# A change to a kernel

A Trainium2 kernel in Tile. Each change is traced through the code before it is run; then its result is given, and at the end why.

## The inputs

From the reference program:

~~~python
D_MODEL = 1024
BATCH = 1
SEQ = 1024
DEPTH = 2
PLE_DIM = 256
ROPE_THETA = 500000.0
MAX_POS_OFFSET = 4096
A_HEAD_DIM = 64
A_HEADS = D_MODEL // (2 * A_HEAD_DIM)
A_ROT = A_HEAD_DIM // 4
A_PATTERNS = ((128, 1), (512, 4), (2048, 16))
B_HEADS = D_MODEL // 128
B_Q_LORA = 3 * D_MODEL // 8
B_KV_LORA = D_MODEL // 4
B_NOPE = 64
B_ROPE = 32
B_V = 64
C_HEAD_DIM = 64
C_HEADS = D_MODEL // (2 * C_HEAD_DIM)
C_ROT = C_HEAD_DIM // 4
D_FF = 256 * math.ceil(8 * D_MODEL / 3 / 256)
CONV_WIDTH = 3
Q_BLOCK = 128
LN_EPS = 1e-5
RMS_EPS = 1e-6
NEG_INF = -1e30
N_AB = (DEPTH + 1) // 2
N_C = DEPTH // 2
ALPHA = (2 * DEPTH) ** 0.25
BETA = (8 * DEPTH) ** -0.25
A_WIDTH = A_HEADS * A_HEAD_DIM
AB_IN = 3 * A_WIDTH + B_Q_LORA + B_KV_LORA + B_ROPE
AB_MIX = A_WIDTH + B_HEADS * B_V
C_QK = C_HEADS * 2 * C_HEAD_DIM
C_MIX = C_HEADS * 2 * C_HEAD_DIM
kernel_name = "hybrid_dilated_mla_diff_encoder"
~~~

The reference program's inputs, by name, type and shape:

~~~text
x: float32 [1, 1024, 1024]
p: float32 [2, 1, 1024, 256]
positions: int32 [1, 1024]
ab_w_in: float32 [1, 1024, 2208]
ab_q_norm: float32 [1, 384]
ab_w_q_up: float32 [1, 384, 768]
ab_kv_norm: float32 [1, 256]
ab_w_kv_up: float32 [1, 256, 1024]
ab_w_out: float32 [1, 1024, 1024]
c_w_qkv: float32 [1, 1024, 3072]
c_lambda: float32 [1, 4, 64]
c_subln: float32 [1, 128]
c_w_out: float32 [1, 1024, 1024]
ln_mix_g: float32 [2, 1024]
ln_mix_b: float32 [2, 1024]
ffn_w_gate: float32 [2, 1024, 2816]
ffn_w_up: float32 [2, 1024, 2816]
ffn_conv_w: float32 [2, 3, 2816]
ffn_conv_b: float32 [2, 2816]
ffn_w_down: float32 [2, 2816, 1024]
ln_ffn_g: float32 [2, 1024]
ln_ffn_b: float32 [2, 1024]
ple_w_gate: float32 [2, 1024, 1024]
ple_w_proj: float32 [2, 256, 1024]
~~~

## The kernel

This version passes the check below. Parts that the changes do not touch are left out, as marked.

~~~python
import math
from contextlib import ExitStack
import concourse.bass as bass
import concourse.tile as tile
from concourse import bass_utils, mybir
from concourse._compat import with_exitstack
F32 = mybir.dt.float32
F32R = mybir.dt.float32r
I32 = mybir.dt.int32
AF = mybir.ActivationFunctionType
ALU = mybir.AluOpType
AX = mybir.AxisListType
P = 128
NT = 8
NK = 8
NF = 22
# ... lines 17 to 22 left out
PE_SLOTS = ((15, 5, 0), (6, 1, 0))
# ... lines 24 to 26 left out
def tile_hybrid_encoder(
    ctx: ExitStack,
    tc: tile.TileContext,
    x_in: bass.AP,
# ... lines 31 to 51 left out
    w_gate: bass.AP,
    w_up: bass.AP,
# ... lines 54 to 56 left out
    w_pp: bass.AP,
    out: bass.AP,
):
    nc = tc.nc
    cp = ctx.enter_context(tc.tile_pool(name="cp", bufs=1))
    sm = ctx.enter_context(tc.tile_pool(name="sm", bufs=6))
    up = ctx.enter_context(tc.tile_pool(name="up", bufs=N_UNITS))
    ps = ctx.enter_context(tc.tile_pool(name="ps", bufs=2, space=bass.MemoryType.PSUM))
    dr = ctx.enter_context(tc.tile_pool(name="dr", bufs=1, space=bass.MemoryType.DRAM))
    count = [0]
    def nm(s):
        count[0] += 1
        return f"{s}_{count[0]}"
    def unit(s, shape, dt=F32):
        return up.tile(shape, dt, tag="u", name=nm(s))
    def runit(s, shape):
# ... lines 73 to 84 stand in the diff
    def new_region(kb):
        if region[0] is not None:
            region[0].close()
        region[0] = Region(kb)
    def rtile(s, shape, dt=F32R):
        return region[0].tile(s, shape, dt)
    def small(s, shape, dt=F32, bufs=6):
        return sm.tile(shape, dt, tag=s, name=nm(s), bufs=bufs)
    def mid1(s, shape, dt=F32, tag="nat"):
        return sm.tile(shape, dt, tag=tag, name=nm(s), bufs=3 if tag == "nat" else 2)
    def mid2(s, shape, dt=F32):
        return sm.tile(shape, dt, tag="mid2", name=nm(s), bufs=4)
    def big(s, shape, dt=F32):
        return sm.tile(shape, dt, tag="big", name=nm(s), bufs=1)
    def bank(s):
        return ps.tile([P, 512], F32, tag="b", name=nm(s), bufs=4)
    def banks2(s):
        return ps.tile([P, 1024], F32, tag="s", name=nm(s), bufs=2)
# ... lines 103 to 110 left out
    def lo_part(lo, src, hi):
        nc.vector.tensor_tensor(lo, src, f32(hi), op=ALU.subtract)
    def split(raw, h, l, hi=None, lo=None):
        if hi is nc.scalar:
            nc.scalar.copy(h, raw)
        else:
            pool_copy(h, raw)
        (lo or nc.vector).tensor_tensor(l, raw, f32(h), op=ALU.subtract)
    def load_split(dram, shape, s, make=runit, hi=None, lo=None):
        r = region[0].raw(s + "r", shape)
        nc.sync.dma_start(out=r, in_=dram)
        h, l = make(s + "h", shape), make(s + "l", shape)
        split(r, h, l, hi, lo)
# ... lines 124 to 142 left out
    def rope_tables():
# ... lines 144 to 157 left out
        c2 = 1.9350051879882812e-3
        c3 = two_pi - c1 - c2
        res = []
        for quarter, shift in ((0.0, 0.0), (0.25, math.pi / 2)):
            k = mid2("k", shp)
# ... lines 163 to 165 left out
            nc.vector.tensor_scalar(k, k, big_c, None, op0=ALU.subtract)
            for j, c in enumerate((c1, c2, c3)):
# ... lines 168 to 172 left out
            res.append(r)
# ... lines 174 to 181 left out
    def rope(src, dst, c2, s2, n, half):
        shp = [P, n, 2 * half]
        t1 = small("rope1", shp, bufs=2)
        t2 = small("rope2", shp, bufs=2)
        cb = c2.unsqueeze(1).to_broadcast(shp)
        sb = s2.unsqueeze(1).to_broadcast(shp)
        eng = nc.gpsimd
        eng.tensor_tensor(t1, src, cb, op=ALU.mult)
# ... lines 190 to 196 left out
    convt = cp.tile([P, 2, NF, 4], F32, name="convt")
# ... lines 198 to 201 left out
    def constants():
# ... lines 203 to 212 left out
        nc.vector.tensor_tensor(neglam, lam2[:, 1:2], lam2[:, 0:1], op=ALU.subtract)
        nc.vector.tensor_scalar(neglam, neglam, LAM_INIT, None, op0=ALU.subtract)
    mix = [dr.tile([NK, P, 1024], F32, name=f"mix{i}") for i in range(2)]
    pes = [dr.tile([NT, P, 1024], F32, name=f"pes{i}") for i in range(2)]
    xres = dr.tile([NT, P, 1024], F32, name="xres")
    xmid = [dr.tile([NT, P, 1024], F32, name=f"xmid{i}") for i in range(2)]
    gated = [dr.tile([NF, P, 1024], F32, name=f"gated{i}") for i in range(2)]
    def transposed(xn, put):
        for b in range(2):
            pt = blocks(bank("xt"))
            for j in range(4):
                k = 4 * b + j
                transpose(pt[:, j, :], xn[:, k * P:(k + 1) * P])
            put(b, pt)
    class XTok:
        def __init__(self):
            self.h, self.l, self.raw = [None] * NT, [None] * NT, {}
        def put(self, t, xn):
            self.h[t] = runit("xth", [P, NK, P])
            self.l[t] = runit("xtl", [P, NK, P])
            def put(b, pt):
                h, l = self.h[t][:, 4 * b:4 * b + 4, :], self.l[t][:, 4 * b:4 * b + 4, :]
                nc.scalar.copy(h, pt)
                lo_part(l, pt, h)
            transposed(xn, put)
        def begin(self, t, blk):
            raw = unit("x0r", [P, NK, P])
            self.h[t], self.l[t] = runit("xth", [P, NK, P]), runit("xtl", [P, NK, P])
            blk.w = []
            for i in range(4):
                ks = slice(2 * i, 2 * i + 2)
                nc.sync.dma_start(out=raw[:, ks], in_=xT_in[t, :, ks])
                blk.load_part(i, True)
                nc.scalar.copy(self.h[t][:, ks], raw[:, ks])
                lo_part(self.l[t][:, ks], raw[:, ks], self.h[t][:, ks])
        def load(self, t):
            self.raw[t] = unit("x0r", [P, NK, P])
            nc.sync.dma_start(out=self.raw[t], in_=xT_in[t])
        def split(self, t):
            self.h[t], self.l[t] = runit("xth", [P, NK, P]), runit("xtl", [P, NK, P])
            raw = self.raw.pop(t)
            nc.scalar.copy(self.h[t], raw)
            lo_part(self.l[t], raw, self.h[t])
        def tok(self, k, t):
            return self.h[t][:, k, :], self.l[t][:, k, :]
    def add(o, a, b, op=ALU.add, eng=None):
        (eng or nc.vector).tensor_tensor(f32(o), f32(a), f32(b), op=op)
    def split_value(v, h, l, hi=None):
        if hi is nc.gpsimd:
            pool_copy(h, v)
        else:
            nc.scalar.copy(h, v)
        lo_part(l, v, h)
    class XSeven:
        def __init__(self):
            self.h, self.l, self.t2 = {}, {}, None
        def make(self, name, n=2):
            for x in (self.h, self.l):
                x.setdefault(name, []).extend(runit("x" + name, [P, 2, 512]) for _ in range(n))
        def put(self, t, xn):
            if t == 0:
                self.make("b00")
                self.make("b10")
            if t == 4:
                self.make("t1")
                self.make("b11")
                self.t2 = [unit("t2", [P, 2, 512]) for _ in range(2)]
            if t >= 4:
                t1 = mid2("t1", [P, 4, P])
            def put(b, pt):
                for j in range(2):
                    src, at = pt[:, 2 * j:2 * j + 2, :], (slice(None), slice(None), tk(t))
                    if t < 4 or b == 1:
                        name = ("b00" if b == 0 else "b10") if t < 4 else "b11"
                        h, l = self.h[name][j][at], self.l[name][j][at]
                        nc.scalar.copy(h, src)
                        lo_part(l, src, h)
                    v = t1[:, 2 * j:2 * j + 2, :] if t >= 4 else None
                    if t >= 4 and b == 0:
                        add(v, src, self.h["b00"][j][at], ALU.subtract)
                        add(v, v, self.l["b00"][j][at], ALU.subtract)
                        split_value(v, self.h["t1"][j][at], self.l["t1"][j][at])
# ... lines 295 to 315 stand in the diff
        def __init__(self):
            self.h = [runit("pth", [P, 4, 256]) for _ in range(2)]
            self.l = [runit("ptl", [P, 4, 256]) for _ in range(2)]
        def put(self, t, pr):
            sl = slice((t % 2) * P, (t % 2) * P + P)
            def put(b, pt):
                nc.scalar.copy(self.h[b][:, :, sl], pt)
                lo_part(self.l[b][:, :, sl], pt, self.h[b][:, :, sl])
            transposed(pr, put)
        def terms(self):
            return [(k, self.h[k // 4][:, k % 4, :], self.l[k // 4][:, k % 4, :]) for k in range(NK)]
    class PTA:
        def __init__(self, t):
            self.hf, self.base = t // 4, (t % 4) // 2
            self.h = [runit("pth", [P, 4, 256]), runit("pth", [P, 3, 256])]
# ... lines 331 to 334 left out
        def put(self, t, e):
            sl = slice((t % 2) * P, (t % 2) * P + P)
            lo, n = other_tiles(t)
            for x, first, blk, m in ((0, 0, 0, 4), (1, 4, lo - self.base, n)):
                pt = blocks(bank("xt"))
                for j in range(m):
                    transpose(pt[:, j, :], e[:, (first + j) * P:(first + j + 1) * P])
                h, l = self.h[x][:, blk:blk + m, sl], self.l[x][:, blk:blk + m, sl]
                nc.scalar.copy(h, pt[:, 0:m, :])
                lo_part(l, pt[:, 0:m, :], h)
# ... lines 345 to 347 left out
    def other_tiles(t):
        lo, hi = max(t % 4 - 1, 0), min(t % 4 + 1, 3)
        return lo, hi - lo + 1
    def exp_rows(dst, s, negmax, l):
        nc.scalar.activation(dst, s, AF.Exp, bias=negmax, scale=1.0, accum_out=l)
    def av_pair(vat, odd, pt, oT, q4):
        po = bank("av")[:, 0:256]
        terms = pt.terms()
        for n, (k, h, l) in enumerate(terms):
            nc.tensor.matmul(po, lhsT=vat(k), rhs=h, start=n == 0, stop=False)
            nc.tensor.matmul(po, lhsT=vat(k), rhs=l, start=False, stop=n == len(terms) - 1)
        m, c = (slice(64, 128), slice(0, 64)) if odd else (slice(0, 64), slice(64, 128))
        tmp = mid1("avt", [P, 256], tag="avt")
        nc.scalar.copy(tmp[m, :], po[c, :])
        nc.vector.tensor_tensor(oT[m, q4 * 256:q4 * 256 + 256], po[m, :], tmp[m, :], op=ALU.add)
    class Plan:
        def __init__(self):
            self.at = {}
        def add(self, slot, place, *steps):
            self.at.setdefault((slot, place), []).extend(steps)
        def spread(self, steps, first, last):
            n = last - first + 1
            for j, step in enumerate(steps):
                self.add(first + j * n // len(steps), "mid", step)
        def run(self, slot, place):
            for step in self.at.get((slot, place), ()):
                step()
    def pipeline(items, plan):
        n = len(items)
        items[0].prep()
        items[1].prep()
        items[2].prep()
        plan.run(-1, "first")
        items[0].a()
        plan.run(-1, "last")
        pending = None
        for i in range(n):
            plan.run(i, "first")
            if i + 1 < n:
                items[i + 1].a()
            if i + 3 < n:
                items[i + 3].prep()
            plan.run(i, "mid")
            if pending is not None:
                pending.c()
                pending = None
            items[i].b()
            if items[i].t % 2 == 1:
                pending = items[i]
            plan.run(i, "last")
        pending.c()
    class Block64:
        def __init__(self, xt, wdram, is_a):
            self.xt, self.wdram, self.is_a = xt, wdram, is_a
# ... lines 402 to 404 left out
        def load(self, idle=False):
            self.w = []
            for i in range(4):
                self.load_part(i, idle or self.is_a)
        def load_part(self, i, idle):
            if idle:
                hi, lo = nc.gpsimd if i % 2 else nc.scalar, nc.vector
            else:
                hi, lo = nc.gpsimd, nc.gpsimd if i else nc.vector
# ... lines 414 to 420 left out
        def project(self, t, lag=1):
# ... lines 422 to 428 left out
            for k in range(NK):
                xh, xl = self.xt.tok(k, t)
                wh, wl = self.w[k // 2]
# ... lines 432 to 475 left out
    class ItemA:
# ... lines 477 to 509 left out
        def c(self):
            if self.j == 0 and self.t == 1:
                self.st["oT"] = unit("oT", [P, 1024])
            oT = self.st["oT"]
# ... lines 514 to 517 left out
    class BlockB:
# ... lines 519 to 523 left out
        def steps(self):
            out = []
            if self.pr % 2 == 0:
                out += [self.g.load] + [lambda t=t: self.g.project(t) for t in range(NT)]
            out.append(self.load)
            out += [lambda t=t: self.project(t) for t in range(NT)]
            return out
        def load(self):
            self.w = self.cT.gain_split(w_kvup[self.pr], [P, 2, 256], 3, "wk")
# ... lines 533 to 562 left out
    class GroupB:
# ... lines 564 to 566 left out
        def load(self):
            self.w = (self.cT.gain_split(w_qup[self.g, :, 0:2, :], [P, 2, 384], 0, "wq")
                      + self.cT.gain_split(w_qup[self.g, :, 2:3, :], [P, 1, 384], 2, "wq"))
# ... lines 570 to 608 left out
    class Latent:
# ... lines 610 to 629 left out
        def load(self, n, dram):
            self.w = [load_split(dram[:, 2 * i:2 * i + 2, :], [P, 2, n], "wb", rtile, nc.gpsimd if i % 2 else nc.scalar) for i in range(4)]
        def steps(self):
            out = [lambda t=t: self.project(t, 384) for t in range(NT)]
            out += [lambda: self.load(288, w_ckv)]
            out += [lambda t=t: self.project(t, 288) for t in range(NT)]
            out += [self.turn]
            return out
        def project(self, t, n):
# ... lines 639 to 645 left out
            for k in range(NK):
                xh, xl = self.xt.tok(k, t)
                wh, wl = self.w[k // 2]
# ... lines 649 to 673 left out
    class ItemC:
# ... lines 675 to 696 left out
        def c(self):
            oT = self.st["oT"]
# ... lines 699 to 758 left out
    def last_plan(plan, i, first, end):
        w, wp, pp = [], [], []
        def load():
            new_region(4)
            for k in range(2):
                wp.append(load_split(w_pp[i, k], [P, 1024], "wp", rtile))
                pp.append(load_split(pT_in[i, :, k, :], [P, 1024], "pp", rtile if k == 0 else runit))
# ... lines 766 to 776 left out
        mid, late, hold = PE_SLOTS[i]
        plan.add(first - 1, "mid", load)
        for t in range(NT):
            for n in range(2):
                j = 2 * t + n
                slot = end if j >= 16 - hold else first + j * mid // (16 - hold)
                plan.add(slot, "mid", lambda t=t, n=n: project(t, n))
        for k in range(NK):
            plan.add(first + late + k * (end - first - late) // NK, "mid", lambda k=k: weight(k))
        mt = MixTiles(i)
        plan.add(end - MT_SLOT[i], "mid", lambda: mt.seven(0))
        return w, mt
    def mixer_ab(xt):
        mask = big("mask", [P, 1664])
        st = {}
        last = {}
        def sink(i):
            def f(oT):
                if i < 7:
                    nc.sync.dma_start(out=mix[0][i], in_=oT)
                last["oT"] = oT
            return f
        ablk = [Block64(xt, w_a[i], True) for i in range(4)]
        new_region(3)
        xt.begin(0, ablk[0])
        for t in range(1, 4):
            xt.load(t)
        xt.split(1)
        rope_tables()
        for t in range(NT):
            if t + 4 < NT:
                xt.load(t + 4)
# ... lines 809 to 812 left out
            if t + 2 < NT:
                xt.split(t + 2)
            ablk[0].project(t, 2)
        ablk[0].keys(NT - 2)
        cT = Latent(xt)
        grp = [GroupB(cT, g) for g in range(2)]
        bblk = [BlockB(cT, grp[i // 2], i) for i in range(4)]
        items, plan = [], Plan()
        for i in range(4):
            sti = {"sink": sink(i)}
            items += [ItemA(ablk[i], j, t, mask, sti) for j in range(2) for t in range(NT)]
            if i < 3:
                ablk[i + 1].plan(plan, 16 * i - 1, 2)
            else:
                plan.add(16 * i - 1, "mid", lambda: cT.load(384, w_cq))
                plan.spread(cT.steps() + bblk[0].steps(), 16 * i, 16 * i + 13)
                plan.add(16 * i + 14, "mid", lambda: bblk[0].keys(NT - 1))
        for i in range(4):
            sti = {"sink": sink(4 + i)}
            items += [ItemB(bblk[i], j, t, sti) for j in range(2) for t in range(NT)]
            if i < 3:
                plan.spread(bblk[i + 1].steps(), 64 + 16 * i, 64 + 16 * i + 13)
                plan.add(64 + 16 * i + 14, "mid", lambda i=i: bblk[i + 1].keys(NT - 1))
            else:
                w, mt = last_plan(plan, 0, 112, 127)
        plan.add(-1, "first", lambda: ablk[0].keys(NT - 1))
        plan.add(-1, "last", lambda: ablk[1].load(True), lambda: ablk[1].project(0))
        pipeline(items, plan)
        return w, mt, last["oT"]
    def mixer_c(xt, late):
        new_region(3)
        oT2 = big("oT2", [P, 2, 1024])
        last = {}
        def sink(i):
            def f(oT):
                if i < 7:
                    nc.sync.dma_start(out=mix[1][i], in_=oT)
                last["oT"] = oT
            return f
        blk = [Block64(xt, w_c[i], False) for i in range(8)]
        blk[0].load(True)
        for t in range(NT):
            blk[0].project(t, 2)
            if t == 1:
                late()
        blk[0].keys(NT - 2)
        items, plan = [], Plan()
        for i in range(8):
            sti = {"sink": sink(i), "oT": oT2[:, i % 2, :] if i < 7 else unit("oT", [P, 1024])}
            items += [ItemC(blk[i], t, sti) for t in range(NT)]
            if i < 7:
                blk[i + 1].plan(plan, 8 * i - 1, 1)
            else:
                w, mt = last_plan(plan, 1, 56, 63)
        plan.add(-1, "first", lambda: blk[0].keys(NT - 1))
# ... lines 868 to 874 stand in the diff
            if t < NT:
                if t not in m:
                    mt.seven(t)
                mt.last(t, oT)
# ... lines 879 to 937 stand in the diff
            if name == "a00":
                s = banks2("pa")
                self.o["a00"], self.two = s[:, 0:512], s[:, 512:1024]
            else:
                self.o[name] = self.two if name == "s2" else bank("pb")
            wh, wl = self.w.h[name], self.w.l[name]
            for k in range(4):
                xh, xl = self.xt.tok(self.X[name], k)
                mm3(self.o[name], wh[:, k, :], wl[:, k, :], xh, xl, k == 0, k == 3)
        def read(self):
            def plus(o, a, name):
                nc.vector.tensor_tensor(o, a, self.o[name], op=ALU.add)
# ... lines 950 to 956 stand in the diff
                if name == "m":
                    self.m = mid2("m", [P, 512])
                    nc.scalar.copy(self.m, self.o["a00"])
                elif name == "u2":
                    u = unit("u", [P, 2, 512])
                    self.u2, self.u3 = u[:, 0, :], u[:, 1, :]
                    plus(self.u2, self.m, "s2")
                elif name == "u3":
                    plus(self.u3, self.u2, "s3")
                elif name == "c11":
                    self.c11 = mid2("c11", [P, 512])
# ... lines 968 to 975 stand in the diff
                elif name == "c01":
                    plus(self.u2, self.u2, "s4")
                    self.c01 = self.u2
                had.discard(name)
# ... lines 980 to 991 stand in the diff
                nc.vector.scalar_tensor_tensor(c[:, to:to + n], src, cw[:, j:j + 1], c[:, to:to + n],
# ... lines 993 to 1002 stand in the diff
                if name == "c10":
                    gate(f + nh, 1, pr.c10, pr.c11)
                if name == "c01":
                    gate(f, 0, pr.c00, pr.c01)
            else:
                if name == ("c00" if f else "c01"):
                    times(0, 0, pr.c00)
                if name == "c10":
                    times(1, 0, pr.c10)
                    times(1, 1, pr.c11)
                    spill(1, f + nh)
                if name == "c01":
                    times(0, 1, pr.c01)
                    spill(0, f)
        def finished(n):
            if n >= 0:
# ... lines 1019 to 1073 stand in the diff
        def load(n):
            f = fs[n]
            out = []
            for dram, hi in ((w_down[i, f], nc.gpsimd), (gated[i][f], nc.scalar)):
                v = unit("dr", [P, 1024]) if n < 2 * GRP else region[0].raw("dr", [P, 1024])
                nc.sync.dma_start(out=v, in_=dram)
                h, l = runit("dh", [P, 1024]), runit("dl", [P, 1024])
# ... lines 1081 to 1086 stand in the diff
                    before(t)
                for n in range(2):
                    sl = slice(512 * n, 512 * n + 512)
                    po = bank("pd")
                    for a, (wh, wl, gh, gl) in enumerate(group):
                        mm3(po, gh[:, t * P:(t + 1) * P], gl[:, t * P:(t + 1) * P], wh[:, sl], wl[:, sl],
                            a == 0, a == len(group) - 1)
                    if first:
                        nc.vector.scalar_tensor_tensor(xns[t][:, sl], xns[t][:, sl], ALPHA, po,
# ... lines 1096 to 1108 stand in the diff
            for a in range(n + 2 * GRP, n + 3 * GRP):
                if a < NF:
                    load(a)
            if n + GRP >= NF:
                before = prefetch()
            down([ready.pop(a) for a in range(n, n + GRP)], n == 0, before)
    class Embedding:
        def __init__(self, i, xns, sink):
            self.i, self.xns, self.sink = i, xns, sink
            self.w, self.st, self.rows = [], {}, {}
        def load(self):
            for k in range(NK):
                self.w.append(load_split(w_ple[self.i, k], [P, 1024], "wg", rtile if k < 3 else runit, nc.scalar,
                                         nc.gpsimd if k % 2 else nc.vector))
            self.ln = LN(ln_fg[self.i], ln_fb[self.i])
            def before(t):
                if t == 2:
                    self.stats(0, False)
                if t == 5:
                    self.apply(0)
                if t == 6:
                    self.stats(1, False)
                if t == 7:
                    self.turn(0)
            return before
        def stats(self, t, pin=True):
            if t < NT:
                pe = unit("pe", [P, 1024])
                nc.sync.dma_start(out=pe, in_=pes[self.i][t])
                self.st[t] = (pe,)
                self.rows[t] = self.ln.stats(self.xns[t], pin)
        def apply(self, t):
            if t < NT:
                self.ln.apply(self.xns[t], self.rows.pop(t), True)
# ... lines 1143 to 1145 left out
        def turn(self, t):
            if t < NT:
                tt = XTok()
                tt.put(t, self.xns[t])
                self.st[t] += (tt,)
        def linear(self, t):
            pe, tt = self.st.pop(t)
            xn = self.xns[t]
            sg = unit("sg", [P, 1024])
            pg = banks2("pg")
            for n in range(2):
                sl = slice(512 * n, 512 * n + 512)
                for k in range(NK):
                    xh, xl = tt.tok(k, t)
                    wh, wl = self.w[k]
                    mm3(pg[:, sl], xh, xl, wh[:, sl], wl[:, sl], k == 0, k == NK - 1)
                nc.scalar.activation(sg[:, sl], pg[:, sl], AF.Sigmoid)
                nc.vector.tensor_tensor(sg[:, sl], sg[:, sl], pe[:, sl], op=ALU.mult)
                (nc.vector if t == NT - 1 else nc.gpsimd).tensor_tensor(xn[:, sl], xn[:, sl], sg[:, sl], op=ALU.add)
                if n == 0:
                    self.turn(t + 1)
        def run(self):
            self.apply(1)
            for t in range(NT):
                self.norm(t + 2)
                self.linear(t)
                if t:
                    self.sink(t - 1, self.xns[t - 1])
            return lambda: self.sink(NT - 1, self.xns[NT - 1])
    xt = XTok()
    for i in range(2):
        if i == 0:
            w, mt, oT = mixer_ab(xt)
        else:
# ... lines 1180 to 1186 stand in the diff
                nc.sync.dma_start(out=xres[t], in_=xn)
                xt.put(t, xn)
        else:
# ... lines 1190 to 1196 stand in the diff
    late()
    region[0].close()
_INVF_A = [1.0, 0.193922758102417, 0.03760603070259094, 0.00729266507551074, 0.001414213445968926,
           0.00027424818836152554, 5.3182957344688475e-05, 1.0313385246263351e-05]
_INVF_B = [1.0, 0.44036662578582764, 0.193922758102417, 0.08539710193872452, 0.03760603070259094,
           0.016560440883040428, 0.00729266507551074, 0.0032114461064338684, 0.001414213445968926,
           0.0006227724370546639, 0.00027424818836152554, 0.00012076974235242233, 5.3182957344688475e-05,
           2.3419997887685895e-05, 1.0313385246263351e-05, 4.541670477919979e-06]
def _even_odd(a):
    import numpy as np
    return np.concatenate([a[0::2], a[1::2]], 0)
def _layout(inputs):
    import numpy as np
    g = {k: np.asarray(v) for k, v in inputs.items()}
    a = {}
# ... lines 1212 to 1223 left out
    def ktiles(w):
        return w.reshape(-1, 128, w.shape[-1])
    wi = g["ab_w_in"][0]
    blocks = []
    for pr in range(4):
        s = slice(128 * pr, 128 * pr + 128)
        blocks.append(np.concatenate([wi[:, 0:512][:, s], wi[:, 512:1024][:, s], wi[:, 1024:1536][:, s]], 1))
# ... lines 1231 to 1247 left out
    for n, k in (("w_gate", "ffn_w_gate"), ("w_up", "ffn_w_up")):
        a[n] = g[k].reshape(2, 8, 128, 22, 128).transpose(0, 3, 2, 1, 4)
    cw = np.concatenate([g["ffn_conv_w"], g["ffn_conv_b"][:, None, :]], 1)
    a["conv"] = cw.reshape(2, 4, 22, 128).transpose(3, 0, 2, 1)
# ... lines 1252 to 1254 left out
    return {k: np.ascontiguousarray(v) for k, v in a.items()}
def kernel(**inputs):
# ... lines 1257 to 1262 left out
    for name, a in _layout(inputs).items():
        arrays[f"in_{name}_dram"] = a
        args.append(nc.dram_tensor(f"in_{name}_dram", a.shape, _mybir.dt.from_np(a.dtype), kind="ExternalInput").ap())
    args.append(nc.dram_tensor("out_0_dram", (8, 128, 1024), F32, kind="ExternalOutput").ap())
# ... lines 1267 to 1270 left out
~~~

## The check

Each version is built for the chip and then run in the instruction-level simulator with its race detector on. The run must end, and the outputs must be finite and agree with the reference within bounds. A version can fail by a data race, a semaphore race, a deadlock, NaN or inf, wrong values, a read of memory that it has not written, or a refusal by the build. The simulator fills memory that was never written with NaN and refuses most reads of bytes that still belong to an earlier tile. Tile gives a tile its slot at its first write; tiles of one tag take their slots in the order in which the code first writes them, while other ready work may be reordered; a deadlock over slots is found when the kernel is built.

## Change 1, to the kernel above

~~~diff
--- before.py
+++ after.py
@@ -73,12 +73,12 @@
         return unit(s, shape, F32R)
     class Region:
         def __init__(self, kb):
-            self.cm = tc.tile_pool(name=nm("rg"), bufs={2: 16, 3: 8, 4: 6}[kb])
+            self.cm = tc.tile_pool(name=nm("rg"), bufs=8 if kb == 3 else 6)
             self.pool = self.cm.__enter__()
         def tile(self, s, shape, dt=F32R):
             return self.pool.tile(shape, dt, tag="r", name=nm(s))
-        def raw(self, s, shape):
-            return self.pool.tile(shape, F32, tag="raw", name=nm(s), bufs=2)
+        def raw(self, s, shape, dt=F32):
+            return self.pool.tile(shape, dt, tag="raw", name=nm(s), bufs=2)
         def close(self):
             self.cm.__exit__(None, None, None)
     region = [None]
@@ -295,21 +295,21 @@
                     if t >= 4 and b == 1:
                         add(self.t2[j][at], src, v, ALU.subtract)
             transposed(xn, put)
-        def finish(self):
-            for j in range(2):
-                for n in ("t2", "t3", "t4"):
-                    self.make(n, 1)
-                h, l = ({n: x[j] for n, x in d.items() if len(x) > j} for d in (self.h, self.l))
-                t2 = self.t2[j]
-                t3, t4 = unit("t3", [P, 2, 512]), unit("t4", [P, 2, 512])
-                split_value(t2, h["t2"], l["t2"])
-                add(t3, t2, h["b00"], ALU.subtract)
-                add(t4, h["b10"], t2, ALU.subtract)
-                add(t3, t3, l["b00"], ALU.subtract, nc.gpsimd)
-                add(t4, t4, l["b10"])
+        def finish(self, j, temps):
+            for n in ("t2", "t3", "t4"):
+                self.make(n, 1)
+            h, l = ({n: x[j] for n, x in d.items() if len(x) > j} for d in (self.h, self.l))
+            t2, (t3, t4) = self.t2[j], temps
+            add(t3, t2, h["b00"], ALU.subtract)
+            add(t3, t3, l["b00"], ALU.subtract, nc.gpsimd)
+            add(t4, h["b10"], t2, ALU.subtract)
+            add(t4, t4, l["b10"], ALU.add, nc.gpsimd)
+            split_value(t2, h["t2"], l["t2"])
+            self.t2[j] = None
+            def step():
+                split_value(t3, h["t3"], l["t3"])
                 split_value(t4, h["t4"], l["t4"])
-                split_value(t3, h["t3"], l["t3"])
-            self.t2 = None
+            return step
         def tok(self, name, k):
             return self.h[name][k // 2][:, k % 2, :], self.l[name][k // 2][:, k % 2, :]
     class PT:
@@ -868,7 +868,7 @@
         plan.add(-1, "last", lambda: blk[1].load(True), lambda: blk[1].project(0))
         pipeline(items, plan)
         return w, mt, last["oT"]
-    def out_proj(i, w, mt, oT, xsrc, xt):
+    def out_proj(i, w, mt, oT, xsrc, xt, early):
         ln = LN(ln_mg[i], ln_mb[i])
         xns, m = [], mt.m
         def load(t):
@@ -879,59 +879,65 @@
         def residual(t):
             xns.append(unit("xn", [P, 1024]))
             nc.sync.dma_start(out=xns[t], in_=xsrc[t])
-        def linear(t):
+        def linear(t, beside):
             mh, ml = m.pop(t)
             xr = xns[t]
             for n in range(2):
                 sl = slice(512 * n, 512 * n + 512)
                 po = bank("po")
                 for k in range(NK):
+                    if n == 1 and k == NK // 2:
+                        beside()
                     mm3(po, mh[:, k, :], ml[:, k, :], w[k][0][:, sl], w[k][1][:, sl], k == 0, k == NK - 1)
                 nc.vector.scalar_tensor_tensor(xr[:, sl], xr[:, sl], ALPHA, po, op0=ALU.mult, op1=ALU.add)
         load(0)
         for t in range(NT):
             residual(t)
             load(t + 1)
-            linear(t)
-            if t:
-                xt.put(t - 1, xns[t - 1])
-            ln(xns[t], t == NT - 1)
+            if t == NT - 1:
+                early(0)
+                def beside():
+                    xt.put(t - 1, xns[t - 1])
+                    early(1)
+                linear(t, beside)
+            else:
+                linear(t, lambda: None)
+                if t:
+                    xt.put(t - 1, xns[t - 1])
+            ln(xns[t], t >= NT - 2)
             nc.sync.dma_start(out=xmid[i][t], in_=xns[t])
         return lambda: xt.put(NT - 1, xns[NT - 1])
     class Weights:
         def __init__(self, dram, f):
             self.dram, self.f = dram, f
-            self.r = None
+            self.v, self.h, self.l = {}, {}, {}
         def load(self):
             self.r = [unit("wf", [P, NK, P]) for _ in range(2)]
             for r, f in zip(self.r, (self.f, self.f + NF // 2)):
                 nc.sync.dma_start(out=r, in_=self.dram[f])
-        def steps(self, make=None):
-            def sums():
-                (a00, a01), (a10, a11) = ((r[:, 0:4, :], r[:, 4:8, :]) for r in self.r)
-                if make:
-                    s1, s2, s3, s4 = (make("ws", [P, 4, P], F32) for _ in range(4))
-                else:
-                    s12, s34 = (unit("ws", [P, 2, 4, P]) for _ in range(2))
-                    s1, s2, s3, s4 = s12[:, 0], s12[:, 1], s34[:, 0], s34[:, 1]
-                add(s1, a10, a11, ALU.add, nc.gpsimd)
-                add(s3, a00, a10, ALU.subtract, nc.gpsimd)
-                add(s2, s1, a00, ALU.subtract)
-                add(s4, a01, s2, ALU.subtract)
-                self.v = {"a00": a00, "a01": a01, "a11": a11, "s1": s1, "s2": s2, "s3": s3, "s4": s4}
-                self.h, self.l = {}, {}
-            def part(name, hi):
-                def f():
-                    self.h[name], self.l[name] = rtile("wh", [P, 4, P]), rtile("wl", [P, 4, P])
-                    split_value(self.v[name], self.h[name], self.l[name], hi)
-                return f
-            return [sums] + [part(n, hi) for n, hi in (
-                ("a00", None), ("s2", None), ("s3", nc.gpsimd), ("s1", None), ("a01", nc.gpsimd), ("a11", nc.gpsimd), ("s4", None))]
+            self.v["a00"], self.v["a01"] = self.r[0][:, 0:4, :], self.r[0][:, 4:8, :]
+        def sums(self, eng=None):
+            (a00, a01), (a10, a11) = ((r[:, 0:4, :], r[:, 4:8, :]) for r in self.r)
+            s12, s34 = (unit("ws", [P, 2, 4, P]) for _ in range(2))
+            s1, s2, s3, s4 = s12[:, 0], s12[:, 1], s34[:, 0], s34[:, 1]
+            add(s1, a10, a11, ALU.add, nc.gpsimd)
+            add(s2, s1, a00, ALU.subtract, eng)
+            add(s4, a01, s2, ALU.subtract, eng)
+            add(s3, a00, a10, ALU.subtract, nc.gpsimd)
+            self.v.update({"a11": a11, "s1": s1, "s2": s2, "s3": s3, "s4": s4})
+        HI = {"s3", "a01", "a11"}
+        def split(self, name, raw=None):
+            raw = name in ("a00", "a01") if raw is None else raw
+            hl = region[0].raw("w", [P, 2, 4, P], F32R) if raw else rtile("w", [P, 2, 4, P])
+            self.h[name], self.l[name] = hl[:, 0], hl[:, 1]
+            split_value(self.v[name], hl[:, 0], hl[:, 1], nc.gpsimd if name in self.HI else None)
+        def steps(self):
+            return [self.sums] + [lambda n=n: self.split(n) for n in Products.ORDER]
     class Products:
         ORDER = ("a00", "s2", "s3", "s1", "a01", "a11", "s4")
         X = {"a00": "b00", "s2": "t2", "s3": "t3", "s1": "t1", "a01": "b10", "a11": "t4", "s4": "b11"}
         def __init__(self, w, xt):
-            self.w, self.xt, self.o = w, xt, {}
+            self.w, self.xt, self.o, self.c00 = w, xt, {}, None
             self.sums = [("m", ("a00",)), ("u2", ("s2",)), ("u3", ("s3",)), ("c11", ("s1",)), ("c00", ("a01",)),
                          ("c10", ("a11",)), ("c01", ("s4",))]
         def product(self, name):
@@ -950,7 +956,7 @@
             out = []
             had = set(x for x, _ in self.sums)
             for name, need in list(self.sums):
-                before = {"m": (), "u2": ("m",), "u3": ("u2",), "c11": ("u3",), "c00": ("u2",), "c10": ("u3", "c11"),
+                before = {"m": (), "u2": ("m",), "u3": ("u2",), "c11": ("u3",), "c00": ("m",) if self.c00 is not None else ("u2",), "c10": ("u3", "c11"),
                           "c01": ("c11",)}[name]
                 if any(x not in self.o for x in need) or any(x in had for x in before):
                     continue
@@ -968,8 +974,9 @@
                     plus(self.c11, self.u3, "s1")
                     plus(self.u2, self.u2, "s1")
                 elif name == "c00":
-                    plus(self.m, self.m, "a01")
-                    self.c00 = self.m
+                    if self.c00 is None:
+                        self.c00 = self.m
+                    plus(self.c00, self.m, "a01")
                 elif name == "c10":
                     plus(self.u3, self.u3, "a11")
                     self.c10 = self.u3
@@ -980,12 +987,24 @@
                 out.append(name)
             self.sums = [x for x in self.sums if x[0] in had]
             return out
-    def ffn(i, xt, late, prefetch):
+    def ffn_weights(i):
+        return [Weights((w_gate, w_up)[m % 2][i], m // 2) for m in range(NF)]
+    def ffn_early(w):
+        def early(n):
+            if n == 0:
+                w[0].load()
+                w[1].load()
+            else:
+                w[0].split("a00")
+                w[0].split("a01")
+        return early
+    def ffn(i, w, xt, late, prefetch):
         nh = NF // 2
-        w = [Weights((w_gate, w_up)[m % 2][i], m // 2) for m in range(NF)]
-        c2 = big("c", [P, 2, 1024])
+        late_c = []
+        def new_c():
+            late_c.append(big("c", [P, 2, 1024]))
         def gate(f, n, even, odd):
-            c, cw = c2[:, n, :], convt[:, i, f, :]
+            c, cw = late_c[0][:, n, :], convt[:, i, f, :]
             for to, src in ((0, even), (512, odd)):
                 nc.scalar.activation(c[:, to:to + 512], src, AF.Identity, bias=cw[:, 3:4], scale=cw[:, 1:2])
             for j, to, src, n in ((0, 1, odd[:, 0:511], 511), (2, 0, odd, 512), (0, 512, even, 512), (2, 512, even[:, 1:512], 511)):
@@ -993,10 +1012,10 @@
                                                op0=ALU.mult, op1=ALU.add)
             nc.scalar.activation(c, c, AF.Gelu_apprx_tanh)
         def times(n, odd, u):
-            c = c2[:, n, 512 * odd:512 * odd + 512]
+            c = late_c[0][:, n, 512 * odd:512 * odd + 512]
             nc.vector.tensor_tensor(c, c, u, op=ALU.mult)
         def spill(n, f):
-            nc.sync.dma_start(out=gated[i][f], in_=c2[:, n, :])
+            nc.sync.dma_start(out=gated[i][f], in_=late_c[0][:, n, :])
         def use(pr, m, name):
             f = m // 2
             if m % 2 == 0:
@@ -1019,55 +1038,6 @@
                 m = order[n][0]
                 for name in pr[m].read():
                     use(pr[m], m, name)
-        new_region(2)
-        w[0].load()
-        w[1].load()
-        pr = [Products(w[m], xt) for m in range(NF)]
-        steps = [w[m].steps(rtile) for m in range(2)]
-        for j in range(2):
-            steps[0][j]()
-        steps[0][5]()
-        for j in range(2):
-            steps[1][j]()
-        steps[1][5]()
-        order = [(0, "a00"), (0, "a01"), (1, "a00"), (1, "a01"), (0, "s1"), (1, "s1"), (0, "s2"), (1, "s2"), (0, "s3"), (1, "s3"),
-                 (0, "a11"), (1, "a11"), (0, "s4"), (1, "s4")]
-        for m in range(2, NF):
-            order += [(m, name) for name in Products.ORDER]
-        n2 = {"s1": 4, "s2": 2, "s3": 3, "a11": 6, "s4": 7}
-        for n, (m, name) in enumerate(order):
-            pr[m].product(name)
-            finished(n - 1)
-            if n == 1:
-                late()
-                for q in ("s1", "s2"):
-                    for a in range(2):
-                        steps[a][n2[q]]()
-                xt.finish()
-            if n == 4:
-                w[2].load()
-                w[3].load()
-            if n in (5, 6, 7):
-                q = ("s3", "a11", "s4")[n - 5]
-                for a in range(2):
-                    steps[a][n2[q]]()
-            if n == 8:
-                steps.append(w[2].steps())
-                todo = list(steps[2])
-            if 8 <= n < 14:
-                for step in todo[:2]:
-                    step()
-                todo = todo[2:]
-            if m >= 2 and m + 1 < NF:
-                j = Products.ORDER.index(name)
-                if j == 0:
-                    steps.append(w[m + 1].steps())
-                    steps[-1][0]()
-                    if m + 2 < NF:
-                        w[m + 2].load()
-                steps[-1][j + 1]()
-        finished(len(order) - 1)
-        new_region(4)
         xns = []
         fs = [f for p in range(nh) for f in (p, p + nh)]
         ready = {}
@@ -1081,6 +1051,70 @@
                 split_value(v, h, l, hi)
                 out += [h, l]
             ready[n] = out
+        def before_down(j):
+            if j in (0, 1):
+                load(j)
+            if j in (2, 3):
+                for t in range(4 * (j - 2), 4 * (j - 2) + 4):
+                    xns.append(unit("xn", [P, 1024]))
+                    nc.sync.dma_start(out=xns[t], in_=xmid[i][t])
+            if j in (4, 5):
+                load(j - 2)
+        pr = [Products(w[m], xt) for m in range(NF)]
+        order = [(0, "a00"), (0, "a01"), (1, "a00"), (1, "a01")]
+        order += [(m, name) for name in ("s1", "s4", "s2", "s3", "a11") for m in range(2)]
+        order += [(m, name) for m in range(2, NF) for name in Products.ORDER]
+        w[0].sums(nc.gpsimd)
+        w[1].split("a00", False)
+        w[1].split("a01", False)
+        w[1].sums(nc.gpsimd)
+        first = [None] * 2
+        todo = []
+        for n, (m, name) in enumerate(order):
+            finished(n - 1)
+            pr[m].product(name)
+            if n == 1:
+                c00 = unit("c00", [P, 2, 512])
+                pr[0].c00, pr[1].c00 = c00[:, 0], c00[:, 1]
+                w[0].split("s1")
+                w[1].split("s1")
+            if n == 2:
+                late()
+                new_c()
+                c2 = late_c[0]
+                first[0] = xt.finish(0, [c2[:, a, :].rearrange("p (k q) -> p k q", k=2) for a in range(2)])
+            if n == 3:
+                w[0].split("s4")
+                w[1].split("s4")
+                w[0].split("s2", True)
+                w[1].split("s2", True)
+            if n == 4:
+                first[1] = xt.finish(1, [unit("t", [P, 2, 512]) for _ in range(2)])
+            if n == 5:
+                w[0].split("s3")
+                first[0]()
+                w[1].split("s3")
+                first[1]()
+            if n == 6:
+                w[0].split("a11")
+                w[1].split("a11")
+                w[2].load()
+            if n == 7:
+                w[3].load()
+                todo = w[2].steps()
+            for _ in range({8: 1, 10: 2, 11: 1, 12: 1, 13: 3}.get(n, 0)):
+                todo.pop(0)()
+            if m >= 2 and m + 1 < NF:
+                j = Products.ORDER.index(name)
+                if j == 0:
+                    todo = w[m + 1].steps()
+                    todo[0]()
+                    if m + 2 < NF:
+                        w[m + 2].load()
+                todo[j + 1]()
+            if m == NF - 1:
+                before_down(Products.ORDER.index(name))
+        finished(len(order) - 1)
         def down(group, first, before=None):
             for t in range(NT):
                 if before:
@@ -1096,13 +1130,6 @@
                                                        op0=ALU.mult, op1=ALU.add)
                     else:
                         nc.vector.tensor_tensor(xns[t][:, sl], xns[t][:, sl], po, op=ALU.add)
-        load(0)
-        load(1)
-        for t in range(NT):
-            xns.append(unit("xn", [P, 1024]))
-            nc.sync.dma_start(out=xns[t], in_=xmid[i][t])
-        load(2)
-        load(3)
         yield xns
         before = None
         for n in range(0, NF, GRP):
@@ -1180,7 +1207,8 @@
             tc.keep_in_program_order(nc.scalar.preload_act_table_set("natural_log_exp_and_others"))
             w, mt, oT = mixer_c(xt, late)
         xh = XSeven()
-        late = out_proj(i, w, mt, oT, x_in if i == 0 else xres, xh)
+        wf = ffn_weights(i)
+        late = out_proj(i, w, mt, oT, x_in if i == 0 else xres, xh, ffn_early(wf))
         if i == 0:
             xt = XTok()
             def sink(t, xn):
@@ -1190,7 +1218,7 @@
             def sink(t, xn):
                 for n in range(2):
                     nc.sync.dma_start(out=out[t, :, 512 * n:512 * n + 512], in_=xn[:, 512 * n:512 * n + 512])
-        work = ffn(i, xh, late, lambda: emb.load())
+        work = ffn(i, wf, xh, late, lambda: emb.load())
         emb = Embedding(i, next(work), sink)
         next(work, None)
         late = emb.run()
~~~

### Trace

**1. The diff, hunk by hunk.**
- `Region`: `bufs=8 if kb == 3 else 6` for tag `r`; `raw` takes a dtype, tag `raw` stays at 2.
- `XSeven.finish(j, temps)`: one half per call, t3/t4 temporaries handed in, last splits returned as a `step`.
- `out_proj`: takes `early`; at t = 7 loads and splits FFN weights beside the last linear.
- `Weights`: high and low parts become one `[P, 2, 4, P]` tile (4 KiB) in tag `r` or `raw`; sums always go to units (tag `u`).
- `Products`: optional preset `c00`; the `c00` read then needs only `m`.
- `ffn`: `big` tile made late, no `new_region(2)`/`new_region(4)`, a new `order` for weights 0 and 1, down loads moved into the last weight's products.
- Driver: `wf` is made before `out_proj`.

**2. Region slots without `new_region(2)`.** Does anything now lack a region? `last_plan` does `new_region(4)`, so tag `r` has 6 slots and `raw` has 2, all 4 KiB. The old `kb == 2` pool held 16 tiles of `[P, 4, P]` (2 KiB), 32 KiB; region 4 is 24 + 8 = 32 KiB. Region 3 stays the larger at 40 KiB, so the region's maximum does not grow.

**3. Tag `raw` in the early phase.** `early(1)` does `w[0].split("a00")` and `w[0].split("a01")`, filling both slots. The next raw tiles are the two `s2` tiles at n = 3. `pr[0].product("a00")` (n = 0) and `("a01")` (n = 1) are the last readers of the first pair, so slots are free. Weight 2's a00 at n = 10 follows the s2 products at n = 8 and 9. In the steady state, at j = 0 a00(m) is consumed, then a00(m+1) written beside a01(m): two. This closes.

**4. Tag `r`, 6 slots.** First writes: a00(1), a01(1), s1(0), s1(1), then at n = 3, after products (1,a00) and (1,a01), s4(0), s4(1): four live. At n = 5, s3 twice; s1(0) and s1(1) have had their products at n = 4 and 5, so s4 ×2 + s3 ×2 = 4. At n = 6 a11 twice: product (0,s4) is done, so five. In the middle, s2(m+1) is written after product s2(m): five. In program order no overfill.

**5. Names and operands.** `Products.ORDER` in `Weights.steps` is looked up at call time, after the class exists. `self.v["a00"]` is set in `load`, `s1`..`s4` in `sums`, and `w[0].sums`/`w[1].sums` run before n = 1 splits. `late_c[0]` is first used by `gate` well after n = 2. The GpSimd adds take SBUF operands only, so the PSUM ban on that engine is not touched. The temporaries in `c2` are read by `first[0]()` at n = 5, before any `gate`.

**6. The new order, written out.** `order += [(m, name) for name in ("s1", "s4", "s2", "s3", "a11") for m in range(2)]` gives:
0 (0,a00), 1 (0,a01), 2 (1,a00), 3 (1,a01), 4 (0,s1), 5 (1,s1), 6 (0,s4), 7 (1,s4), 8 (0,s2), 9 (1,s2), 10 (0,s3), 11 (1,s3), 12 (0,a11), 13 (1,a11).

PSUM: `banks2` tag `s`, 2 slots of two banks, and `bank` tag `b`, `bufs=4`. That is 4 + 4 = 8 banks, all that the Trainium skill's PSUM page gives per partition; no spare exists.

`product` takes: a00 from `banks2` (with `two` reserved), s2 from `self.two`, everything else from `bank("pb")`, tag `b`.

**7. Who frees each `b` slot?** Question: how many `b` tiles wait for a later product?
- a01(0): with `c00` set at n = 1, `c00` needs only `m`. At n = 2 `finished(1)` reads it. Freed. a01(1) likewise at n = 4.
- `late()` at n = 2 takes two `xt` banks, emptied by copies and subtractions into `XSeven`; these finish on their own.
- s1(0), s1(1), at n = 4, 5: their only reader is the `c11` branch, `plus(self.c11, self.u3, "s1")` and `plus(self.u2, self.u2, "s1")`. The table says `"c11": ("u3",)`, and `u3` needs `("s3",)`. Not readable before n = 10 or 11.
- s4(0), s4(1), at n = 6, 7: reader is `c01`, `plus(self.u2, self.u2, "s4")`, with `"c01": ("c11",)`. Again behind s3.

After n = 7, tag `b` holds s1(0), s1(1), s4(0), s4(1): four of four. n = 8 and 9 write `two`, tag `s`, and `u2` is read for both; neither frees a `b` slot.

**8. n = 10.** `pr[0].product("s3")` calls `bank("pb")`: a fifth tile. Its first matmul needs a slot. The slots' holders are released only after `c11` (s1) or `c01` (s4). For weight 0, `c11` needs `u3`, which is `plus(self.u3, self.u2, "s3")`, reading this very product. For weight 1, `c11` needs s3(1), whose first write comes after s3(0) in tag order. So s3(0) waits for a release that waits for s3(0).

**9. Can reordering get out of it?** Tiles of one tag are first written in code order, so s3 cannot overtake s4 in tag `b`. Could a read of s1 come earlier? `read` skips an entry while `any(x in had for x in before)`; `u3` leaves `had` only when `"s3"` is in `self.o`, so the code emits the s1 read after the s3 product. The read depends on u3 by data as well. The cycle does not depend on timing.

The removed order was s1, s1, s2, s2, s3, s3: s1 ×2 + s3 ×2 = 4 slots, and `c11` freed s1(0) once s3(0) was read. Moving s4 ahead of s3 is what adds the fifth.

For m ≥ 2 `ORDER` is a00, s2, s3, s1, a01, a11, s4, where s3 comes before s1, and no such pile-up appears.

**10. Tag `u`, briefly.** At n = 10 the live units are 28 (`XSeven`) + c00 1 + weight 2 and 3 sources 4 + `ws` 2 + two `u` = 37; the removed order gave 36 at a comparable point. `N_UNITS` is in left-out lines, so nothing is claimed from this; any shortage would be the same kind of failure.

**11. The end of `ffn`.** `before_down` loads at the last weight: j = 0 follows the last a00 product, which frees four b00 units; gated f = 0, 11, 1, 12 were spilled at m = 1 and 3. No fault seen.

**12. Weighing.** Regions, raw slots and names hold. The slot cycle over the four-bank tag `b` at product (0,s3) is met on every schedule, and slot deadlocks are found at the build, before any value is computed. The forecast is a deadlock, with s1 and s4 of both first weights holding all four banks.

Verdict before the run: it deadlocks (chance of passing: 4 in 100).

### Result

The version deadlocked.

~~~text
DeadlockException: Deadlock detected!
Tile lngb_3241_15138 (needed by I-15139, InstDMACopy from kernel.py::711) is waiting for a slot of tag 'big' of pool 'sm' (bufs=1); all of that tag's slots are held by c_2480_10451.
Tile pb_2517_10620 (needed by I-10621, InstMatmult from kernel.py::126) is waiting for a slot of tag 'b' of pool 'ps' (bufs=4); all of that tag's slots are held by pb_2493_10492, pb_2502_10519, pb_2505_10546, pb_2510_10569.
Tile w_2525_10688 (needed by I-10689, InstTensorCopy from kernel.py::264) is waiting for a slot of tag 'r' of pool 'rg_2079' (bufs=6); all of that tag's slots are held by w_2503_10532, w_2504_10539, w_2506_10559, w_2507_10562, w_2519_10636, w_2522_10664.
Tile ws_2531_10738 (needed by I-10740, InstTensorTensor from kernel.py::259) is waiting for a slot of tag 'u' of pool 'up' (bufs=36); all of that tag's slots are held by c00_2473_10405, u_2515_10604, u_2516_10618, wf_2509_10566, wf_2511_10582, wf_2512_10583, ws_2513_10598, ws_2514_10599, xb00_2369_9727, xb00_2370_9728, xb00_2371_9729, xb00_2372_9730, xb10_2373_9731, xb10_2374_9732, xb10_2375_9733, xb10_2376_9734, xb11_2425_10111, xb11_2426_10112, xb11_2427_10113, xb11_2428_10114, xt1_2421_10107, xt1_2422_10108, xt1_2423_10109, xt1_2424_10110, xt2_2481_10452, xt2_2482_10453, xt2_2496_10507, xt2 [cut]
If the tiles on a line above must be live at the same time, raise bufs= for their tag or give some of them another tag.
  line 1295, in kernel: with _tile.TileContext(nc) as tc:
~~~

## Trying a fix

Steps 7 and 8 found it: pb_2493, pb_2502, pb_2505 and pb_2510 are s1(0), s1(1), s4(0), s4(1), and pb_2517 is s3(0). PSUM has no spare bank, so the order must defer one s4; delaying s4(1) until after s3(1) keeps s4(0) early.

~~~diff
--- before.py
+++ after.py
@@ -1063,5 +1063,5 @@
         pr = [Products(w[m], xt) for m in range(NF)]
         order = [(0, "a00"), (0, "a01"), (1, "a00"), (1, "a01")]
-        order += [(m, name) for name in ("s1", "s4", "s2", "s3", "a11") for m in range(2)]
+        order += [(0, "s1"), (1, "s1"), (0, "s4"), (0, "s2"), (1, "s2"), (0, "s3"), (1, "s3"), (1, "s4"), (0, "a11"), (1, "a11")]
         order += [(m, name) for m in range(2, NF) for name in Products.ORDER]
         w[0].sums(nc.gpsimd)
~~~

Tag `b` now peaks at four with s3(0); its read then frees s3(0), s1(0) and s4(0) before s3(1). Tag `r` stays within six and `raw` within two. The second `u` would be unit 37 of 36, but weight 2's first source can be freed by its a00 and a01 splits through `raw`, and the message shows `u_2516` placed. Later phases, hidden by the build's stop, are the main risk; passing is more likely than not. Chance of passing: 70 in 100.

The patched version passed the check.

The pass confirms that with `(1, "s4")` behind `(1, "s3")` tag `b` no longer closes a cycle, and that tags `r` and `u` complete; the patched version was not run on a chip. Deferring an `s4` was not the only choice, although the try says that the order must: by the same count, `(1, "s1")` moved behind `(0, "s3")` would also keep tag `b` at four. That order was not run. The patch cures the fault. It gives up part of the change: s4(1) no longer runs ahead of the `s2` and `s3` products. Only s4(0) does.

## Why change 1 failed

The rule comes from the code: a PSUM slot is freed only after its readers, so a product may not wait for a slot when every holder of the tag's slots can be read only after that product or after one behind it in the tag. The removed order kept this: `s3` stood before `s4`, so at most four `b` tiles were live and each weight's `s3` read unlocked that weight's `s1` tile.

On a chip. The build stops while the instructions are being ordered, so no program exists and nothing reaches a chip.

The trace in hindsight. The forecast was right, and by the real cause; steps 7 and 8 decided it.

Step 10 claimed nothing from its count because `N_UNITS` is left out; the message gives 36. The 37 units are reached in program order at n = 10 in the failing version. The `a00` and `a01` splits of weight 2 use tag `raw`, depend on no second `u`, and likely ran ahead to free one source. The patched version keeps the same unit allocations and passes, so they alone do not deadlock.

The `r` wait likewise leaves the count of step 4 standing: that split waits behind `s2`, `s3` and `a11` parts whose products never ran.

The 40 KiB that step 2 gives region 3 is not borne out. The largest tile printed for that region is `[P, 2, 384]`, 3 KiB, which makes 24 + 6 = 30 KiB; some of its tiles are in left-out lines. The conclusion of the step does not need the figure, since region 4 takes 32 KiB before and after the change.

To carry over. When products are reordered over a fixed number of PSUM slots, list for each product the sum that reads it and that sum's predecessors. Then count the tiles still unread when the product that unlocks them asks for its slot.
